# A change to a kernel

A Trainium2 kernel in raw Bass. Each change is traced through the code before it is run; then its result is given, and at the end why.

## The inputs

From the reference program:

~~~python
D_MODEL = 2048
BATCH = 1
SEQ = 256
DEPTH = 1
N_MIXERS = 3
D_FF = 4 * D_MODEL
D_PLE = 256
NORM_EPS = 1e-6
LN_EPS = 1e-5
NEG = -1e30
NSA_HEADS = 16
NSA_KV_HEADS = 4
NSA_HPG = NSA_HEADS // NSA_KV_HEADS
NSA_HEAD_DIM = D_MODEL // NSA_HEADS
NSA_CMP_LEN = 32
NSA_CMP_STRIDE = 16
NSA_CMP_HIDDEN = NSA_HEAD_DIM
NSA_SEL_LEN = 64
NSA_SEL_TOPK = 16
NSA_SEL_LOCAL = 2
NSA_WINDOW = 512
NSA_Q_BLOCK = 32
NSA_FORCE = 1e9
NSA_IN_WIDTH = NSA_HEADS * NSA_HEAD_DIM + 6 * NSA_KV_HEADS * NSA_HEAD_DIM + 3 * NSA_HEADS
CONV_WIDTH = 31
CONV_INNER = D_MODEL
GLA_HEADS = 4
GLA_DK = D_MODEL // 2 // GLA_HEADS
GLA_DV = D_MODEL // GLA_HEADS
GLA_GATE_RANK = 16
GLA_GATE_NORM = 16.0
GLA_CHUNK = 64
GLA_IN_WIDTH = 2 * GLA_HEADS * GLA_DK + 2 * GLA_HEADS * GLA_DV + GLA_GATE_RANK
MIX_WIDTH = D_MODEL
BLOCK = 128
EPS = 1e-6
SWA_HEADS = 16
SWA_KV_HEADS = 2
SWA_HEAD_DIM = 64
SWA_GROUP = SWA_HEADS // SWA_KV_HEADS
WINDOW = 128
REL_BUCKETS = 32
REL_MAX_DIST = 128
MLA_HEADS = 8
def setup_inputs(seed=0):
    out = dict(first_inputs(seed))
    for name, value in second_inputs(seed + 1).items():
        if name != "x":
            out[name + "_2"] = value
    return out
def setup_inputs(seed=0):
    import zlib
    import numpy as np
    out = dict(_drawn_inputs(seed))
    spreads = {}
    factors = {'norm_mix': 8.0,
     'norm_ffn': 3.435,
     'norm_ple': 200.0,
     'norm_final': 2.675,
     'nsa_cmp_pos_k': 8.0,
     'nsa_cmp_pos_v': 8.0,
     'b_mod_2': 3.643,
     'attn_norm_g_2': 8.0,
     'swa_sinks_2': 26.67,
     'rel_bias_2': 3.228,
     'mla_q_norm_g_2': 8.0,
     'mla_kv_norm_g_2': 8.0,
     'mlp_norm_g_2': 6.149,
     'final_norm_g_2': 21.9}
    for name, (base, spread) in spreads.items():
        noise = np.random.default_rng([zlib.crc32(name.encode()), seed]).standard_normal(out[name].shape)
        drawn = base * np.exp(spread * noise) if base else spread * noise
        out[name] = __import__('jax').numpy.asarray(drawn.astype(out[name].dtype))
    for name, factor in factors.items():
        out[name] = (out[name] * factor).astype(out[name].dtype)
    return out
~~~

## The kernel

This version passes the check below. Parts that the changes do not touch are left out, as marked.

~~~python
from contextlib import ExitStack, contextmanager
import concourse.bass as bass
from concourse import mybir
import numpy as np
F32 = mybir.dt.float32
F32R = mybir.dt.float32r
BF16 = mybir.dt.bfloat16
ALU = mybir.AluOpType
ACT = mybir.ActivationFunctionType
AX = mybir.AxisListType
P = 128
S = 256
D = 2048
T = S // P
KC = D // P
BANKS = KC // 2
NW = 512
NG = D // NW
# ... lines 19 to 22 left out
NSA_HEADS, NSA_G, DH = 16, 4, 128
HPG = NSA_HEADS // NSA_G
CMP_LEN, CMP_STRIDE = 32, 16
N_CMP = (S - CMP_LEN) // CMP_STRIDE + 1
CPAD = 32
SWA_HEADS, SWA_KV, SWA_D, WINDOW, BUCKETS = 16, 2, 64, 128, 32
MLA_HEADS, Q_RANK, KV_RANK, NOPE, ROPE, VD = 8, 384, 128, 128, 64, 128
QK = NOPE + ROPE
GT = 3 * P
# ... lines 32 to 35 left out
PARTS = 4
ROWS = P // PARTS
# ... lines 38 to 40 left out
    def at(self, sem, ahead=0):
        v = self.n.get(sem, 0) + ahead
        return self.reg * self.per[sem] + v if self.reg is not None and self.per.get(sem) else v
    def next(self, sem, k=1):
        self.n[sem] = self.n.get(sem, 0) + k
        return self.at(sem)
@contextmanager
def loop(engine, counts, trips, per):
    before = dict(counts.n)
# ... lines 50 to 57 left out
def program(nc, a):
    with ExitStack() as ctx:
# ... lines 60 to 88 left out
        G = area(16384)
        U = area(43008)
# ... lines 91 to 98 left out
        vcmp = place("vcmp", [P, NSA_HEADS, DH], at=G)
        cprob = place("cprob", [P, T, NSA_HEADS, CPAD], at=G + 8192)
        cprobT = place("cprobT", [P, NSA_G, S], at=G + 12288)
# ... lines 102 to 105 left out
        vtok = place("vtok", [P, 2, T, NW], at=U + 32768)
        xn = place("xn", [P, T, D], at=U)
# ... lines 108 to 130 left out
        ident = place("ident", [P, P])
# ... lines 132 to 144 left out
        norm = place("norm", [P, 3, 4])
        affine = place("affine", [P, KC])
# ... lines 147 to 151 left out
        COL = dict(mix=0, ffn=16, ple=32, attn=48, mlp=64, q=80, kv=83, b=P, k=P + 96, v=2 * P, c=2 * P + CMP_LEN)
# ... lines 153 to 155 left out
        tmp = place("tmp", [P, 2, S], at=work)
        ps = ctx.enter_context(nc.psum_tensor("ps", [P, 8, 512], F32))
        modrow = place("modrow", [6 * KC, P], at=work + 4096)
        rows_scratch = nc.dram_tensor("modulation_rows", [6 * KC, P], F32).ap()
        scratch = nc.dram_tensor("bias_by_distance", [SWA_HEADS, 2, GT], F32R).ap()
        def sem(name):
            return ctx.enter_context(nc.semaphore(name))
        landed = [sem(f"landed{i}") for i in range(SLOTS)]
        upper_ready, lower_ready, step_used = sem("upper_ready"), sem("lower_ready"), sem("step_used")
        direct_used = sem("direct_used")
        half_copied, evacuated = sem("half_copied"), sem("evacuated")
# ... lines 167 to 173 left out
        rows_turned, cols_ready, c_sigmoid, c_ready = sem("rows_turned"), sem("cols_ready"), sem("c_sigmoid"), sem("c_ready")
        bias_placed, bias_sum, bias_table, bias_stored = sem("bias_placed"), sem("bias_sum"), sem("bias_table"), sem("bias_stored")
        h_ready, squares, squares_v, mean_ready = sem("h_ready"), sem("squares"), sem("squares_v"), sem("mean_ready")
# ... lines 177 to 182 stand in the diff
        scaled_a, scaled_v, turned, x_upper, x_ready = sem("scaled_a"), sem("scaled_v"), sem("turned"), sem("x_upper"), sem("x_ready")
        mod_cols = sem("mod_cols")
        gain_landed, p_landed, p_turned, p_upper, p_ready = sem("gain_landed"), sem("p_landed"), sem("p_turned"), sem("p_upper"), sem("p_ready")
# ... lines 186 to 189 left out
        cmp_out, cmp_stored = sem("cmp_out"), sem("cmp_stored")
# ... lines 191 to 194 left out
        c_scores, c_shifted, c_exp, c_scaled, c_turned, c_prob = sem("c_scores"), sem("c_shifted"), sem("c_exp"), sem("c_scaled"), sem("c_turned"), sem("c_prob")
        scores, bias_ready, exps, prob_ready = sem("scores"), sem("bias_ready"), sem("exps"), sem("prob_ready")
# ... lines 197 to 202 stand in the diff
        v_stored = sem("v_stored")
        pads_ready, krope_ready, kv_done = sem("pads_ready"), sem("krope_ready"), sem("kv_done")
# ... lines 205 to 225 left out
            return [(0, 2, 0, n), (2, 2, 0, n)]
        def gate_view(t, g, branch):
            return gates[:, t, :].rearrange("p (h b) -> p h b", b=3)[:, HPG * g:HPG * g + HPG, branch]
        NSA_JOBS = [("nsa", g, b) for g in range(NSA_G) for b in range(2)]
        LATE_JOBS = [("swa", i, 0) for i in range(4)] + [("mla", i, 0) for i in range(2)]
        def banks_of(kind):
            return (3, 0) if kind == "nsa" else (0, 3)
        def late_place(kind, j):
            return (1 + j // 2, j % 2) if kind == "nsa" else (1 + j % 2, j // 2)
        def late_scores(sb, kind):
# ... lines 236 to 241 left out
        def _(sp):
# ... lines 243 to 249 left out
            def unit(src, K, N, frees=(lower_ready, 2)):
# ... lines 251 to 255 left out
                sp.dma_start(dst, src).then_inc(landed[slot], 16)
            def mod_unit(row, col):
# ... lines 258 to 261 left out
                src = w_mod[row, col].rearrange("(m b) (q n) -> b q m n", b=ROWS, q=PARTS)
                for m in range(PARTS):
                    sp.dma_start(modraw[:, slot, m * NW:(m + 1) * NW], src[:, :, m, :]).then_inc(mod_landed[slot], 16)
# ... lines 265 to 362 left out
        def _(pool):
            c = Counts()
            def link(op):
                op.then_inc(pool_step, 1)
                pool.wait_ge(pool_step, c.next(pool_step))
# ... lines 368 to 414 left out
            for i in range(4):
                for part in range(2):
                    src = bass.AP(scratch.tensor, (8 * i + part) * GT, [[1, P], [2 * GT, 4], [1, 2 * P]])
                    pool.dma_start(toes[:, part, i], src).then_inc(toe_landed[i], 16)
            pool.wait_ge(pv_done, len(NSA_JOBS) + 4)
            for m, gain in ((2, gain1), (5, gain2)):
                src = bass.AP(rows_scratch.tensor, m * D, [[0, P], [1, D]])
# ... lines 422 to 425 left out
        def _(act):
            c = Counts()
            st = dict(unit=0, step=0)
            def link(op):
                op.then_inc(act_step, 1)
                act.wait_ge(act_step, c.next(act_step))
            def split(K, N, spec, first):
# ... lines 433 to 443 left out
                src = slot_view(raw, slot, K, N)[:, k0:k0 + nk, n0:n0 + nn]
# ... lines 445 to 456 left out
            def group_summed(ahead):
                act.wait_ge(step_used, c.at("steps", -ahead))
            def none(ahead):
                c.next("groups")
            def copy_half(parity):
                def f(ahead):
                    group_summed(ahead)
                    act.wait_ge(evacuated, c.at("groups"))
                    nc.scalar.activation(half[:], ps[:, 4 * parity:4 * parity + 4, S:2 * S],
                                         ACT.Copy).then_inc(half_copied, 1)
                    c.next("groups")
                return f
            def first_half(ahead):
                group_summed(ahead)
                nc.scalar.activation(half[:], ps[:, 0:4, S:2 * S], ACT.Copy).then_inc(half_copied, 1)
                c.next("groups")
            def upper_hidden(g):
                def f(ahead):
                    act.wait_ge(squared, c.next(squared))
                    nc.scalar.activation(hidden[:, 4 * g:4 * g + 4, 0, :], summed[:],
                                         ACT.Copy).then_inc(hidden_upper, 1)
# ... lines 478 to 483 left out
            def squares_ahead(load_roots=True):
                if load_roots:
                    link(nc.scalar.activation(norm[:, 1, 2:3], eps[:, 0:1], ACT.Sqrt))
                if st_groups():
                    act.wait_ge(evacuated, c.at("groups"))
                for i, (o, n) in enumerate(PIECES[:-1]):
                    square(0, i, o, n, act_step)
            def root():
                act.wait_ge(mean_ready, c.next(mean_ready))
                nc.scalar.activation(norm[:, 1, 0:2], norm[:, 0, 0:2], ACT.Sqrt, bias=eps[:, 0:1],
                                     scale=1.0 / D).then_inc(rms_ready, 1)
# ... lines 495 to 499 left out
            def root_of(t):
                act.wait_ge(mean_ready, c.next(mean_ready))
                nc.scalar.activation(norm[:, 1, t:t + 1], norm[:, 0, t:t + 1], ACT.Sqrt, bias=eps[:, 0:1],
                                     scale=1.0 / D).then_inc(rms_ready, 1)
                c.next(rstd_ready)
            def square_sum(g):
                def f(ahead):
                    act.wait_ge(evacuated, c.at("groups"))
                    square(0, g, g * NW, NW, h_squared)
                return f
            def square_gained(g):
                def f(ahead):
                    act.wait_ge(gained, g + 1)
                    square(0, g, g * NW, NW, act_step, sumsq2)
                    if g == NG - 2:
                        square(1, g, g * NW, NW, act_step, sumsq2)
                return f
            def roots_of_both():
                act.wait_ge(mean_ready, c.next(mean_ready))
                nc.scalar.activation(norm[:, 1, 0:2], norm[:, 0, 0:2], ACT.Sqrt, bias=eps[:, 1:2], scale=1.0 / D)
                nc.scalar.activation(norm[:, 1, 2:4], norm[:, 0, 2:4], ACT.Sqrt, bias=eps[:, 0:1],
                                     scale=1.0 / D).then_inc(rms_ready, 1)
                c.next(rstd_ready)
            def rescale(norms):
                for t in range(T):
                    if t:
                        act.wait_ge(scaled_v, 4 * norms)
                    nc.scalar.activation(h[:, t, :], h[:, t, :], ACT.Copy,
                                         scale=norm[:, 2, 2 + t:3 + t]).then_inc(h_rescaled, 1)
            def to_features(gain, shift=None, ahead=SLOTS, behind_scales=None, behind=None):
                if not behind:
                    act.wait_ge(rstd_ready, c.at(rstd_ready))
                b0 = 4 * ((st_groups() + 1) % 2)
                def scale(q):
                    nc.scalar.activation(xn[:, 0, q * NW:(q + 1) * NW], h[:, 0, q * NW:(q + 1) * NW], ACT.Copy,
                                         scale=norm[:, 2, 0:1]).then_inc(scaled_a, 1)
                if not behind:
                    scale(0)
                    scale(1)
                if behind_scales:
                    behind_scales()
                for b in range(BANKS):
                    if b in (1, 3) and not behind:
                        scale((b + 3) // 2)
# ... lines 544 to 551 stand in the diff
                            op = nc.scalar.activation(xs[:, k, 0, :], src, ACT.Identity, scale=gain[:, k:k + 1],
                                                      bias=shift[:, k:k + 1])
                    op.then_inc(x_upper, 1)
# ... lines 555 to 560 left out
            def all_evacuated():
                act.wait_ge(evacuated, c.at("groups"))
# ... lines 563 to 565 left out
            link(nc.scalar.activation(norm[:, 1, 2:3], eps[:, 0:1], ACT.Sigmoid))
# ... lines 567 to 569 left out
            def tile_squares(t, half_):
                def f():
                    if t == 0:
                        if half_ == 0:
                            act.wait_ge(x_first, 16)
                        for i in range(2):
                            act.wait_ge(x_landed[2 * half_ + i], 16)
                    o = half_ * 2 * NW
                    nc.scalar.activation(summed[:].rearrange("p a s -> p (a s)"), h[:, t, o:o + 2 * NW], ACT.Square,
                                         accum_out=sumsq[:, t, half_:half_ + 1]).then_inc(in_squares, 1)
                    act.wait_ge(in_squares, c.next(in_squares))
# ... lines 581 to 596 left out
                def f(ahead):
                    act.wait_ge(hidden_folded, i + 1)
                    nc.scalar.activation(csig[:], ps[:, 2, P:P + NSA_G * N_CMP], ACT.Sigmoid).then_inc(cmp_sigmoid, 1)
                return f
            def hidden_copy(i):
                def f(ahead):
                    act.wait_ge(layer_used, 2 * i + 2)
                    nc.scalar.activation(hsum[:], ps[:, 2, 0:P], ACT.Copy).then_inc(hidden_copied, 1)
                return f
            def gates_half(ahead):
                group_summed(ahead)
                nc.scalar.activation(gsum[:, 0, :], ps[0:48, 4, S:2 * S], ACT.Copy).then_inc(gate_half, 1)
# ... lines 609 to 615 left out
            def scores_out(ahead):
                act.wait_ge(bias_stored, 16)
                act.wait_ge(c_rows, 1)
                nc.scalar.activation(crows[:].rearrange("p u n -> p (u n)"), ps[:, 6:8, :].rearrange("p b n -> p (b n)"),
                                     ACT.Copy).then_inc(c_copied, 1)
            def pause(ahead):
                pass
            group([hidden_copy(0), gates_half, hidden_sigmoid(0), gates_sigmoid, pause, scores_out])
            hidden_copy(1)(0)
            hidden_sigmoid(1)(0)
# ... lines 626 to 637 stand in the diff
                    act.wait_ge(bias_ready, c.next(bias_ready))
                    for j in range(HPG):
                        if kind == "swa" and j == 1:
# ... lines 641 to 645 left out
                        b, half_ = late_place(kind, j)
                        src = ps[:, sb, P * j:P * j + P] if t == 0 else ps[:, sb + b, S * half_:S * half_ + S]
                        o = P * HPG * t + w * j
                        col = HPG * t + j
                        op = nc.scalar.activation(prob[:, n % 2, o:o + w], src, ACT.Exp,
                                                  bias=stat[:, 1, n % 2, col:col + 1], scale=scale,
                                                  accum_out=stat[:, 2, n % 2, col:col + 1])
                    op.then_inc(exps, 1)
            def job_turned(n, kind):
# ... lines 655 to 658 left out
                nc.scalar.activation(probT[:, n % 2, :], ps[:, tb:tb + 3, :].rearrange("p b n -> p (b n)"),
                                     ACT.Copy).then_inc(probT_ready, 1)
# ... lines 661 to 667 left out
            def attention(jobs, base, scale_of, after_first=None, ahead_of_last=0):
                for n in range(len(jobs) + 2):
# ... lines 670 to 680 left out
                    if n >= 2:
                        part = mix_parts(jobs, n - 2, base)
                        if part:
                            k, m, src = part
                            act.wait_ge(pv_done, base + n - 1)
                            nc.scalar.activation(xs[:, k:k + m, 0, :], src, ACT.Copy).then_inc(mix_upper, 1)
# ... lines 687 to 690 left out
            def pin_upper(ahead):
                act.wait_ge(p_turned, 1)
                nc.scalar.activation(pin[:, :, 0, :], ps[:, 2, :].rearrange("p (k s) -> p k s", s=S),
                                     ACT.Copy).then_inc(p_upper, 1)
# ... lines 695 to 697 left out
            def upper_pair(b, bank):
                act.wait_ge(turned, c.next(turned))
                for k in (2 * b, 2 * b + 1):
                    op = nc.scalar.activation(xs[:, k, 0, :], ps[:, bank, S * (k % 2):S * (k % 2) + S], ACT.Copy,
                                              scale=vcol[:, COL["ffn"] + k:COL["ffn"] + k + 1])
                op.then_inc(x_upper, 1)
            def tile_squares(t, half_):
                o = half_ * 2 * NW
                nc.scalar.activation(summed[:].rearrange("p a s -> p (a s)"), h[:, t, o:o + 2 * NW], ACT.Square,
                                     accum_out=sumsq[:, t, half_:half_ + 1]).then_inc(row_squares, 1)
                act.wait_ge(row_squares, c.next(row_squares))
            def raw_features():
                for s in range(8):
                    split(4, NW, std_steps(NW)[s % 2], s % 2 == 0)
                    if s == 2:
                        none(0)
                        bank = 4 * (st_groups() % 2) + 2
# ... lines 715 to 762 left out
                def f(ahead):
                    group_summed(ahead)
                    act.wait_ge(evacuated, c.at("groups"))
                    b = 4 * (c.n["groups"] % 2)
                    nc.scalar.activation(half[:].rearrange("p (t a) s -> p t (a s)", t=T), ps[:, b:b + 2, :],
                                         ACT.Sigmoid).then_inc(ple_gate, 1)
                    c.next("groups")
# ... lines 770 to 802 left out
            def latent_roots(ahead):
                act.wait_ge(lat_squares, 1)
                nc.scalar.activation(norm[:, 1, 0:2], norm[:, 0, 0:2], ACT.Sqrt, bias=eps[:, 0:1], scale=1.0 / Q_RANK)
                nc.scalar.activation(norm[:, 1, 2:4], norm[:, 0, 2:4], ACT.Sqrt, bias=eps[:, 0:1],
                                     scale=1.0 / KV_RANK).then_inc(lat_rms, 1)
            def latent_upper(ahead):
                for k in range(4):
                    act.wait_ge(lat_turned, k // 2 + 1)
                    dst = cqs[:, k, 0, :] if k < 3 else ckvs[:, 0, 0, :]
                    op = nc.scalar.activation(dst, ps[:, 2 + k // 2, S * (k % 2):S * (k % 2) + S], ACT.Copy,
                                              scale=vcol[:, COL["q"] + k:COL["q"] + k + 1])
# ... lines 814 to 880 left out
        def _(dve):
            c = Counts()
            st = dict(unit=0, step=0, mod=0)
            def link(op):
                op.then_inc(dve_step, 1)
                dve.wait_ge(dve_step, c.next(dve_step))
            def split(K, N, spec, first):
# ... lines 888 to 891 left out
                src = slot_view(raw, slot, K, N)[:, k0:k0 + nk, n0:n0 + nn]
# ... lines 893 to 933 left out
            def group_summed(ahead):
                dve.wait_ge(step_used, c.at("steps", -ahead))
            def done(op):
                op.then_inc(evacuated, 1)
                c.next("groups")
            def own_before():
                if c.n.get("groups", 0):
                    dve.wait_ge(evacuated, c.at("groups"))
            def columns_out(parity, dst):
                def f(ahead):
                    dve.wait_ge(half_copied, c.next(half_copied))
                    done(nc.vector.tensor_tensor(dst, ps[:, 4 * parity:4 * parity + 4, 0:S], half[:], ALU.add))
                return f
            def square(parity):
                def f(ahead):
                    dve.wait_ge(half_copied, c.next(half_copied))
                    done(nc.vector.tensor_tensor(summed[:], ps[:, 4 * parity:4 * parity + 4, 0:S], half[:], ALU.add))
                    own_before()
                    nc.vector.scalar_tensor_tensor(summed[:], summed[:], 0.0, summed[:], ALU.max,
                                                   ALU.mult).then_inc(squared, 1)
                return f
            def lower_hidden(g):
                def f(ahead):
                    dve.wait_ge(hidden_upper, c.next(hidden_upper))
                    nc.vector.tensor_tensor(hidden[:, 4 * g:4 * g + 4, 1, :], summed[:],
                                            hidden[:, 4 * g:4 * g + 4, 0, :], ALU.subtract).then_inc(hidden_ready, 1)
# ... lines 960 to 963 left out
                def f(ahead):
                    group_summed(ahead)
                    hv = h[:, :, g * NW:(g + 1) * NW]
                    own_before()
                    if row_scale is not None:
                        for t in range(T):
                            op = nc.vector.scalar_tensor_tensor(hv[:, t], ps[:, 4 * parity + t, :], row_scale[:, t:t + 1], hv[:, t],
                                                                ALU.mult, ALU.add)
                        done(op)
                        return
                    if gain is None:
                        done(nc.vector.tensor_tensor(hv, rows_of(parity), hv, ALU.add))
                        return
                    gv = gain[:, g * NW:(g + 1) * NW].unsqueeze(1).to_broadcast([P, T, NW])
                    sv = half[:].rearrange("p (t a) s -> p t (a s)", t=T)
                    link(nc.vector.tensor_tensor(sv, rows_of(parity), gv, ALU.mult))
                    done(nc.vector.tensor_tensor(hv, sv, hv, ALU.add))
                return f
            def copy_rows(parity, dst):
                def f(ahead):
                    group_summed(ahead)
                    done(nc.vector.tensor_copy(dst, rows_of(parity)[:, :, 0:dst.shape[-1]]))
                return f
            def square_piece(i, junk, sem_):
                o, n = PIECES[i]
                v = h[:, 1, o:o + n]
                nc.vector.tensor_tensor_reduce(junk[:, 0:n], v, v, 1.0, 0.0, ALU.mult, ALU.add,
# ... lines 991 to 997 left out
            def mean(pieces):
                dve.wait_ge(squares, c.next(squares))
                nc.vector.tensor_reduce(norm[:, 0, 0:2], sumsq[:, :, 0:pieces], AX.X, ALU.add).then_inc(mean_ready, 1)
                dve.wait_ge(rms_ready, c.next(rms_ready))
                nc.vector.reciprocal(norm[:, 2, 0:2], norm[:, 1, 0:2]).then_inc(rstd_ready, 1)
# ... lines 1003 to 1007 left out
            def scale_tile(shift=None, gain=None):
                for q in range(4):
                    nc.vector.tensor_scalar(xn[:, 1, q * NW:(q + 1) * NW], h[:, 1, q * NW:(q + 1) * NW],
                                            norm[:, 2, 1:2], None, ALU.mult).then_inc(scaled_v, 1)
                if shift is not None:
                    nc.vector.scalar_tensor_tensor(affine[:], shift[1], 1.0, gain, ALU.add, ALU.mult).then_inc(mod_cols, 1)
# ... lines 1014 to 1031 stand in the diff
                    if shift is not None:
                        dve.wait_ge(x_ready, c.at(x_ready, b + 1))
                    if b >= ahead:
# ... lines 1035 to 1037 left out
                    if mods is not None and b in mods:
                        add_mod(mods[b])
                c.next(x_ready, BANKS)
            def mean_of(t):
                nc.vector.tensor_reduce(norm[:, 0, t:t + 1], sumsq[:, t, 0:len(PIECES)], AX.X, ALU.add).then_inc(mean_ready, 1)
                dve.wait_ge(rms_ready, c.next(rms_ready))
                nc.vector.reciprocal(norm[:, 2, t:t + 1], norm[:, 1, t:t + 1]).then_inc(rstd_ready, 1)
                dve.wait_ge(rstd_ready, c.next(rstd_ready))
            def final_norm(gain, bank):
# ... lines 1047 to 1052 left out
                for t in range(T):
# ... lines 1054 to 1059 left out
                    nc.vector.tensor_tensor(hv, sv, hv, ALU.add).then_inc(tile_added, 1)
# ... lines 1061 to 1067 left out
                    nc.vector.tensor_scalar(h[:, t, o1:o], h[:, t, o1:o], norm[:, 2, t:t + 1], None, ALU.mult).then_inc(out_v, 1)
# ... lines 1069 to 1081 left out
            def input_factor(ahead):
                dve.wait_ge(in_squares, 2 * T)
                nc.vector.tensor_reduce(norm[:, 0, 0:2], sumsq[:, :, 0:2], AX.X, ALU.add).then_inc(mean_ready, 1)
# ... lines 1085 to 1102 left out
            def bias_table_out():
                dve.wait_ge(bias_flipped, 1)
                dve.wait_ge(bias_placed, 1)
                src = ps[0:SWA_HEADS, 4, P:2 * P]
                nc.vector.tensor_copy(table[:, 1, P:2 * P], src).then_inc(bias_upper, 1)
# ... lines 1108 to 1110 left out
                def f(ahead):
                    dst = heads[:, bass.ds(i * 4, 4), :]
                    columns_out(parity, dst)(ahead)
                    factored(i)
# ... lines 1115 to 1122 left out
            def values_out(dst):
                def f(ahead):
                    group_summed(ahead)
                    for t in range(T):
                        op = nc.vector.tensor_scalar(dst[:, t], ps[:, t, :], norm[:, 2, t:t + 1], None, ALU.mult)
                    done(op)
                return f
# ... lines 1130 to 1136 left out
                def f(ahead):
                    own_before()
                    link(nc.vector.memset(what, 0.0))
# ... lines 1140 to 1143 left out
            def blocks(i, half_):
                def f(ahead):
                    src = heads[:, 16 + 4 * i:20 + 4 * i, :].rearrange("p g (m b) -> p g m b", b=CMP_STRIDE)
                    dst = blk[:, CMP_STRIDE * half_:CMP_STRIDE * (half_ + 1), 0:NSA_G * N_CMP].rearrange("p l (g n) -> p g n l", n=N_CMP)
                    o = COL["kv"[i]] + CMP_STRIDE * half_
                    for g in range(NSA_G):
                        op = nc.vector.tensor_tensor(dst[:, g], src[:, g, half_:half_ + N_CMP],
                                                     vcol[:, o:o + CMP_STRIDE].unsqueeze(1).to_broadcast([P, N_CMP, CMP_STRIDE]),
                                                     ALU.add)
                    if half_:
                        op.then_inc(blk_ready, 1)
                return f
            def hidden_silu(i):
                def f(ahead):
                    dve.wait_ge(cmp_sigmoid, i + 1)
                    nc.vector.tensor_tensor(hid[:, :, 3 * CPAD:3 * CPAD + N_CMP],
                                            ps[:, 2, P:P + NSA_G * N_CMP].rearrange("p (g n) -> p g n", n=N_CMP),
                                            csig[:], ALU.mult).then_inc(hid_ready, 1)
                return f
            def keys_out(ahead):
                dve.wait_ge(direct_used, 1)
                nc.vector.tensor_copy(kcmp[:].rearrange("p g n -> p (g n)"), ps[:, 3, 0:P]).then_inc(cmp_stored, 1)
# ... lines 1166 to 1170 left out
            values_out(vtok[:, 0])(1)
            def gates_sum(ahead):
                dve.wait_ge(gate_half, 1)
                done(nc.vector.tensor_tensor(gsum[:, 1, :], ps[0:48, 4, 0:S], gsum[:, 0, :], ALU.add))
# ... lines 1175 to 1180 left out
            for t in range(T):
                for j in range(HPG):
                    src = ps[:, 6 + t, P * j:P * j + P].rearrange("p (g n) -> p g n", n=CPAD)[:, :, 0:N_CMP]
                    dst = cprob[:, t].rearrange("p (g j) n -> p g j n", g=NSA_G)[:, :, j, 0:N_CMP]
                    op = nc.vector.scalar_tensor_tensor(
                        dst, src, DH ** -0.5, cmask[:, 0, t].unsqueeze(1).to_broadcast([P, NSA_G, N_CMP]), ALU.mult, ALU.add)
            link(op)
            link(nc.vector.tensor_reduce(cstat[:, 0, :], flat, AX.X, ALU.max))
# ... lines 1189 to 1195 stand in the diff
                link(nc.vector.reciprocal(cstat[:, 2, :], cstat[:, 1, :]))
                dve.wait_ge(gate_ready, 1)
                dve.wait_ge(bias_stored, 16)
# ... lines 1199 to 1201 left out
                for t in range(T):
                    op = nc.vector.tensor_tensor(cprob[:, t, :, 0:N_CMP], cprob[:, t, :, 0:N_CMP],
                                                 cmask[:, 1, t].unsqueeze(1).to_broadcast([P, NSA_HEADS, N_CMP]), ALU.mult)
# ... lines 1205 to 1221 stand in the diff
                    return
                dve.wait_ge(mix_upper, c.next(mix_upper))
                if kind == "swa":
                    k, w, src = 2 * i, 2, ps[:, 6 + i % 2, :].rearrange("p (c s) -> p c s", s=S)
                else:
                    k, w = (4 * i if kind == "nsa" else 8 + 4 * i), 4
                    src = ps[:, 6:8, :].rearrange("p b (c s) -> p (b c) s", s=S)
                nc.vector.tensor_tensor(xs[:, k:k + w, 1, :], src, xs[:, k:k + w, 0, :],
                                        ALU.subtract).then_inc(mix_ready, 1)
            SCORE_SCALE = {"nsa": DH ** -0.5, "swa": 1.0, "mla": QK ** -0.5}
            def maxima(job, m, t):
# ... lines 1233 to 1235 left out
                src = ps[:, sb, :].rearrange("p (h k) -> p h k", k=P) if t == 0 else late_scores(sb, kind)
                top = stat[:, 0, par, HPG * t:HPG * t + HPG]
                tops = top if t == 0 or kind == "nsa" else top.rearrange("p (c b) -> p c b", b=2)
                link(nc.vector.tensor_reduce(tops, src, AX.X, ALU.max))
                minus = stat[:, 1, par, HPG * t:HPG * t + HPG]
                if kind == "swa":
# ... lines 1242 to 1244 left out
                    nc.vector.tensor_tensor(stat[:, 4, par, HPG * t:HPG * t + HPG], sinks[:, heads_], minus,
                                            ALU.add).then_inc(sink_ready, 1)
# ... lines 1247 to 1314 left out
            def raw_features(p0, mods):
                bank = 4 * ((p0 + NG - 1) % 2) + 2
# ... lines 1317 to 1397 left out
                def f(ahead):
                    sv, hv = half[:].rearrange("p (t a) s -> p t (a s)", t=T), h[:, :, g * NW:(g + 1) * NW]
                    dve.wait_ge(ple_gate, c.next(ple_gate))
                    link(nc.vector.tensor_tensor(sv, sv, embed[:, :, g * NW:(g + 1) * NW], ALU.mult))
                    done(nc.vector.tensor_tensor(hv, sv, hv, ALU.add))
# ... lines 1403 to 1409 left out
                def f(ahead):
                    own_before()
                    square_sums(g, sumsq)
                    dve.wait_ge(gain_landed, 16)
                    dve.wait_ge(h_squared, g + 1)
                    hv = h[:, :, g * NW:(g + 1) * NW]
                    nc.vector.tensor_tensor(hv, hv, gainrow[:, g * NW:(g + 1) * NW].unsqueeze(1).to_broadcast([P, T, NW]),
                                            ALU.mult).then_inc(gained, 1)
                    if g < NG - 2:
                        dve.wait_ge(gained, g + 1)
                        square_sums(g, sumsq2)
# ... lines 1421 to 1459 left out
                def f(ahead):
                    dve.wait_ge(half_copied, c.next(half_copied))
                    done(nc.vector.tensor_tensor(dst, ps[:, 4 * parity:4 * parity + 4, 0:S], half[:], ALU.add))
                    own_before()
                    link(nc.vector.tensor_scalar(dst, dst, SWA_D ** -0.5, None, ALU.mult))
# ... lines 1465 to 1471 left out
                def f(ahead):
                    if t == 0:
                        copy_rows(1 - p0, tok[:, :, NW:832])(ahead)
                        own_before()
                    for i, (o, n) in enumerate(LATENTS):
                        op = nc.vector.tensor_tensor_reduce(half_flat[:, 0:n], tok[:, t, o:o + n], tok[:, t, o:o + n], 1.0, 0.0,
                                                            ALU.mult, ALU.add, norm[:, 0, 2 * i + t:2 * i + t + 1])
                        if t and i:
                            op.then_inc(lat_squares, 1)
                            dve.wait_ge(lat_squares, 1)
                        else:
                            link(op)
# ... lines 1484 to 1556 left out
            shift = (modcol[:, 3, :], modcol[:, 4, :])
# ... lines 1558 to 1563 left out
        def _(pe):
# ... lines 1565 to 1637 left out
            def group_raw(form, x):
                p = st["par"] = (st["par"] + 1) % 2
                b0 = 4 * (1 - p)
                c.next("groups")
                def turn(b):
                    if b == 0:
                        pe.wait_ge(x_first, 16)
                    else:
                        pe.wait_ge(x_landed[b // 2], 16)
                    for k in (2 * b, 2 * b + 1):
                        for t in range(T):
                            o = S * (k % 2) + t * P
                            op = nc.tensor.transpose(ps[:, b0 + b % 4, o:o + P], h[:, t, k * P:(k + 1) * P], ident[:])
                    op.then_inc(turned, 1)
                turn(0)
                keep_running(4)
                turn(1)
                turn_c()
                keep_running(1)
                for s in range(8):
                    pe.wait_ge(x_ready, s + 1)
# ... lines 1659 to 1662 left out
                    for b in (2, 3) if s == 0 else (s + 3,) if s < 5 else ():
                        turn(b)
            def group_turned(form, norms, filler=None):
                p = st["par"] = (st["par"] + 1) % 2
                b0 = 4 * (1 - p)
                if filler is None:
                    if c.n.get("groups", 0):
# ... lines 1670 to 1683 stand in the diff
                if filler:
                    filler()
                    c.next("groups")
                for s in range(8):
                    pe.wait_ge(x_ready, BANKS * norms + s + 1)
# ... lines 1689 to 1694 stand in the diff
                pe.wait_ge(evacuated, c.at("groups", before))
                for i in range(PARTS):
                    op = nc.tensor.transpose(ps[:, 2, i * P:(i + 1) * P], modacc[:, i * P:(i + 1) * P], ident[:])
                op.then_inc(mod_summed, 1)
            def keep_running(count):
                for _ in range(count):
                    mm(ps[:, 3, 0:P], flip[:], ident[:], start=True, stop=True)
# ... lines 1702 to 1704 left out
            nc.tensor.transpose(ps[:, 1, 0:KC], vrow[0:KC, 0, :], ident[0:KC, 0:KC]).then_inc(mix_turned, 1)
            def turn_c():
                pe.wait_ge(c_spread, 1)
                nc.tensor.transpose(ps[:, 6, 0:PARTS * KC], vrow[0:PARTS * KC, 4, :],
                                    ident[0:PARTS * KC, 0:PARTS * KC]).then_inc(c_turned_in, 1)
            def turn_vectors():
                pe.wait_ge(wide_ready, 1)
                pe.wait_ge(evacuated, 1)
                for t in range(T):
                    op = nc.tensor.transpose(ps[:, 1, t * P:(t + 1) * P], rstd_wide[:, t, :], ident[:])
                op.then_inc(wide_turned, 1)
                pe.wait_ge(rows_landed, 16 * 9)
                for j, n in ((0, 84), (1, P), (2, CMP_LEN)):
                    op = nc.tensor.transpose(ps[:, 0, j * P:j * P + n], vrow[0:n, j, :], ident[0:n, 0:n])
# ... lines 1719 to 1746 left out
            def fold_hidden(i):
                def f():
                    pe.wait_ge(hidden_copied, i + 1)
                    out = ps[:, 2, P:P + NSA_G * N_CMP]
                    mm(out, hsum[:], ident[:, 0:NSA_G * N_CMP], start=True, stop=False)
                    mm(out, hsum[:], ident[:, 64:64 + NSA_G * N_CMP], start=False, stop=True).then_inc(hidden_folded, 1)
                return f
            def compressed_keys():
# ... lines 1755 to 1757 left out
                mm(ps[:, 3, 0:P], w, hid[:, :, 3 * CPAD:4 * CPAD], start=True, stop=True).then_inc(direct_used, 1)
            def compressed_scores():
                pe.wait_ge(cmp_stored, 1)
# ... lines 1761 to 1793 left out
            def compressed_values():
                pe.wait_ge(c_shifted, 1)
                w = second_w[:, 1, :]
                pe.wait_ge(hid_ready, 2)
                for g in range(NSA_G):
                    if g == 2:
                        pe.wait_ge(evacuated, c.at("groups"))
                    for j in range(HPG):
                        op = mm(ps[:, (6, 7, 0, 1)[g], j * DH:(j + 1) * DH], hid[:, g, (3 - j) * CPAD:(7 - j) * CPAD], w,
                                start=True, stop=True)
                    if g % 2:
                        op.then_inc(direct_used, 1)
            def score(n, kind, i, b):
# ... lines 1807 to 1809 left out
                for t in range(T):
# ... lines 1811 to 1813 left out
                    if n == len(NSA_JOBS) and t == 1:
                        pe.wait_ge(evacuated, c.at("groups"))
                    outs = []
                    for j in range(HPG):
                        bank, half_ = late_place(kind, j)
# ... lines 1819 to 1857 left out
                    op.then_inc(scores, 1)
            def turn_probs(n, kind):
                tb = banks_of(kind)[1]
# ... lines 1861 to 1866 stand in the diff
                    nc.tensor.transpose(ps[:, bank, o:o + P], p[:, P * j:P * j + P], ident[:])
                    nc.tensor.transpose(ps[:, bank, o + P:o + S], p[:, 512 + S * j:512 + S * j + P], ident[:])
                    op = nc.tensor.transpose(ps[:, tb + 2, P * j:P * j + P], p[:, 512 + S * j + P:512 + S * j + S], ident[:])
# ... lines 1870 to 1875 stand in the diff
                    c.next(mix_ready)
                for j in range(HPG):
                    hh = HPG * i + j
# ... lines 1879 to 1883 left out
                    else:
                        out = ps[:, 6 + j // 2, S * (j % 2):S * (j % 2) + S]
                        first = j % 2 == 0 and not b
                        v = [vtok[:, b, kt, i * DH:(i + 1) * DH] if kind == "nsa" else vb[:, kt, hh, :] for kt in range(T)]
                    if kind == "nsa" and not b:
                        mm(out, vcmp[:, hh, :], cprobT[:, i, :], start=first, stop=False, skip_group_check=True)
# ... lines 1890 to 1905 left out
            def product_behind(jobs, base, ready_at, second_at, also={}):
# ... lines 1907 to 1914 left out
                    turn_probs(base + last, jobs[last][0])
                def behind_second():
                    mix(base + last, *jobs[last])
# ... lines 1918 to 1930 stand in the diff
                pe.wait_ge(p_landed, 16)
                for k in range(2):
                    for t in range(T):
                        o = S * k + t * P
                        op = nc.tensor.transpose(ps[:, 2, o:o + P], prow[:, t, k * P:(k + 1) * P], ident[:])
# ... lines 1936 to 1941 left out
            def turn_raw(b):
                def f():
                    pe.wait_ge(evacuated, last_out if b >= 6 else last_out - 1 if b >= 4 else last_out - 2)
                    if b >= 2:
                        pe.wait_ge(x_ready, BANKS + b - 1)
                    for k in (2 * b, 2 * b + 1):
                        for t in range(T):
                            o = S * (k % 2) + t * P
                            op = nc.tensor.transpose(ps[:, raw_bank + b % 2, o:o + P], h[:, t, k * P:(k + 1) * P], ident[:])
                    op.then_inc(turned, 1)
                return f
            def features_ready(s):
                pe.wait_ge(x_ready, BANKS + s + 1)
# ... lines 1955 to 1994 left out
            def last_embed():
                pe.wait_ge(evacuated, ffn_groups + 2)
                embed_group(q0 + 2)
            pe.wait_ge(evacuated, ffn_groups - 1)
# ... lines 1999 to 2002 left out
            pe.wait_ge(evacuated, ffn_groups)
# ... lines 2004 to 2110 left out
def shape_constants():
    half_ = ROPE // 2
# ... lines 2113 to 2136 left out
~~~

## The check

Each version is built for the chip and then run in the instruction-level simulator with its race detector on. The run must end, and the outputs must be finite and agree with the reference within bounds. A version can fail by a data race, a semaphore race, a deadlock, NaN or inf, wrong values, a read of memory that it has not written, or a refusal by the build. The simulator fills memory that was never written with NaN and refuses most reads of bytes that still belong to an earlier tile. The race detector takes semaphore waits and drains, with what follows from them, as order. Queue order serves between TensorE's matmuls and transposes, except in the row-tile case below; on another engine it does not order a compute instruction's write after an earlier compute instruction's read, whatever the distance. It also counts as data races, when nothing orders them, two engines on one PSUM bank and 32-partition quadrant, reads included; two matmuls from different row tiles of one tiling mode into one bank and quadrant; and two Pool instructions in which different Q7 cores both read or both write the same 16 partitions, the cores being counted from each operand's start partition. A wait on an engine's compute instruction covers its earlier compute instructions. Most reads of SBUF or PSUM bytes last written under another tensor's name are refused, padding included.

## Change 1, to the kernel above

~~~diff
--- before.py
+++ after.py
@@ -177,6 +177,7 @@
         rms_ready, rstd_ready = sem("rms_ready"), sem("rstd_ready")
         h_squared, gained, h_rescaled = sem("h_squared"), sem("gained"), sem("h_rescaled")
         row_squares, row_scales = sem("row_squares"), sem("row_scales")
+        first_upper, first_shifted = sem("first_upper"), sem("first_shifted")
         tile_summed, embed_out = sem("tile_summed"), sem("embed_out")
         tile_done, tile_added, early_squares, pregained = sem("tile_done"), sem("tile_added"), sem("early_squares"), sem("pregained")
         out_a, out_v = sem("out_a"), sem("out_v")
@@ -197,6 +198,7 @@
         prob_turned, probT_ready, mixed, mix_upper, mix_ready = sem("prob_turned"), sem("probT_ready"), sem("mixed"), sem("mix_upper"), sem("mix_ready")
         bias_column, bias_flipped, bias_upper = sem("bias_column"), sem("bias_flipped"), sem("bias_upper")
         sink_ready, kn_first = sem("sink_ready"), sem("kn_first")
+        values_stored = sem("values_stored")
         toe_landed = [sem(f"toe_landed{i}") for i in range(4)]
         sink_gap = sem("sink_gap")
         lat_squares, lat_rms, lat_scaled, lat_turned, lat_upper, lat_ready = sem("lat_squares"), sem("lat_rms"), sem("lat_scaled"), sem("lat_turned"), sem("lat_upper"), sem("lat_ready")
@@ -544,8 +546,14 @@
                     if b == 0 and shift is not None:
                         act.wait_ge(mod_cols, c.next(mod_cols))
                     act.wait_ge(turned, c.next(turned))
+                    if b == 1 and shift is not None:
+                        act.wait_ge(first_shifted, c.next(first_shifted))
                     for k in (2 * b, 2 * b + 1):
-                        src = ps[:, b0 + b % 4, S * (k % 2):S * (k % 2) + S]
+                        bank, half_ = (b % 4, k % 2) if shift is None or b >= 2 else (k % 2, k // 2)
+                        src = ps[:, b0 + bank, S * half_:S * half_ + S]
+                        if k == 1 and shift is not None:
+                            op.then_inc(first_upper, 1)
+                            act.wait_ge(first_shifted, c.next(first_shifted))
                         if shift is None:
                             op = nc.scalar.activation(xs[:, k, 0, :], src, ACT.Copy, scale=gain[:, k:k + 1])
                         else:
@@ -626,12 +634,19 @@
             direct_units()
             for _ in range(3):
                 none(0)
+            group_summed(0)
+            for t in range(T):
+                op = nc.scalar.activation(vtok[:, 1, t, :], ps[:, t, :], ACT.Copy, scale=norm[:, 2, t:t + 1])
+            op.then_inc(evacuated, 1)
             act.wait_ge(c_shifted, 1)
             cp = cprob[:].rearrange("p t h n -> p (t h) n")[:, :, 0:N_CMP]
             nc.scalar.activation(cp, cp, ACT.Exp).then_inc(c_exp, 1)
             def compressed_turned():
+                act.wait_ge(direct_used, 3)
+                nc.scalar.activation(vcmp[:, 8:16, :].rearrange("p h n -> p (h n)"), ps[:, 0:2, :].rearrange("p b n -> p (b n)"),
+                                     ACT.Copy).then_inc(values_stored, 1)
                 act.wait_ge(c_turned, 1)
-                nc.scalar.activation(cprobT[:].rearrange("p g s -> p (g s)"), ps[:, 1:3, :].rearrange("p b n -> p (b n)"),
+                nc.scalar.activation(cprobT[:].rearrange("p g s -> p (g s)"), ps[:, 6:8, :].rearrange("p b n -> p (b n)"),
                                      ACT.Copy).then_inc(c_prob, 1)
             def job_exps(n, kind, scale):
                 for t in range(T):
@@ -1014,18 +1029,30 @@
                     dve.wait_ge(mod_cols, c.next(mod_cols))
             def to_features(gain, shift=None, ahead=SLOTS - 1, mods=None, behind=None):
                 b0 = 4 * ((c.n.get("groups", 0) + 1) % 2)
+                def shifted(k, bank, half_):
+                    return nc.vector.tensor_scalar(tmp[:, k % 2, :], ps[:, b0 + bank, S * half_:S * half_ + S], affine[:, k:k + 1],
+                                                   shift[0][:, k:k + 1], ALU.mult, ALU.add)
                 for b in range(BANKS):
-                    dve.wait_ge(x_upper, c.next(x_upper))
-                    for k in (2 * b, 2 * b + 1):
-                        src = ps[:, b0 + b % 4, S * (k % 2):S * (k % 2) + S]
-                        if shift is None:
+                    if shift is None:
+                        dve.wait_ge(x_upper, c.next(x_upper))
+                        for k in (2 * b, 2 * b + 1):
+                            src = ps[:, b0 + b % 4, S * (k % 2):S * (k % 2) + S]
                             op = nc.vector.scalar_tensor_tensor(xs[:, k, 1, :], src, gain[:, k:k + 1], xs[:, k, 0, :],
                                                                 ALU.mult, ALU.subtract)
-                        else:
-                            op = nc.vector.tensor_scalar(tmp[:, k % 2, :], src, affine[:, k:k + 1],
-                                                         shift[0][:, k:k + 1], ALU.mult, ALU.add)
+                    elif b == 0:
+                        dve.wait_ge(turned, c.at(x_ready, 1))
+                        shifted(1, 1, 0).then_inc(first_shifted, 1)
+                        dve.wait_ge(first_upper, c.next(first_upper))
+                        shifted(0, 0, 0).then_inc(first_shifted, 1)
+                        dve.wait_ge(first_shifted, c.next(first_shifted, 2))
+                        dve.wait_ge(x_upper, c.next(x_upper))
+                    else:
+                        dve.wait_ge(x_upper, c.next(x_upper))
+                        for k in (2 * b, 2 * b + 1):
+                            bank, half_ = (k % 2, k // 2) if b == 1 else (b % 4, k % 2)
+                            op = shifted(k, bank, half_)
+                        link(op)
                     if shift is not None:
-                        link(op)
                         op = nc.vector.tensor_tensor(xs[:, 2 * b:2 * b + 2, 1, :], tmp[:], xs[:, 2 * b:2 * b + 2, 0, :],
                                                      ALU.subtract)
                     op.then_inc(x_ready, 1)
@@ -1189,7 +1216,7 @@
             nc.vector.tensor_tensor(flat, flat, cstat[:, 0, :].unsqueeze(2).to_broadcast([P, T * NSA_HEADS, N_CMP]),
                                     ALU.subtract).then_inc(c_shifted, 1)
             hidden_silu(1)(0)
-            values_out(vtok[:, 1])(0)
+            c.next("groups")
             def compressed_probs():
                 dve.wait_ge(c_exp, 1)
                 link(nc.vector.tensor_reduce(cstat[:, 1, :], flat, AX.X, ALU.add))
@@ -1205,17 +1232,13 @@
                 link(op)
                 nc.vector.tensor_tensor(flat, flat, cstat[:, 2, :].unsqueeze(2).to_broadcast([P, T * NSA_HEADS, N_CMP]),
                                         ALU.mult).then_inc(c_scaled, 1)
-            def compressed_values(i):
-                def f():
-                    b = 6 * (1 - i)
-                    dve.wait_ge(direct_used, 1 + i + 1)
-                    nc.vector.tensor_copy(vcmp[:, 8 * i:8 * i + 8, :].rearrange("p h n -> p (h n)"),
-                                          ps[:, b:b + 2, :].rearrange("p b n -> p (b n)")).then_inc(cmp_stored, 1)
-                return f
+            def compressed_values():
+                dve.wait_ge(direct_used, 2)
+                nc.vector.tensor_copy(vcmp[:, 0:8, :].rearrange("p h n -> p (h n)"),
+                                      ps[:, 6:8, :].rearrange("p b n -> p (b n)")).then_inc(cmp_stored, 1)
             def both_ahead():
                 compressed_probs()
-                compressed_values(0)()
-                compressed_values(1)()
+                compressed_values()
             def mix_lower(jobs, n):
                 kind, i, b = jobs[n]
                 if kind == "nsa" and not b:
@@ -1670,14 +1693,16 @@
                         pe.wait_ge(evacuated, c.at("groups"))
                     c.next("groups")
                 scaled = 4 * (norms - 2)
+                crossed = norms >= 3
                 def turn(b):
                     if b % 2 == 0:
                         pe.wait_ge(scaled_a, scaled + b // 2 + 1)
                         pe.wait_ge(scaled_v, scaled + b // 2 + 1)
                     for k in (2 * b, 2 * b + 1):
                         for t in range(T):
-                            o = S * (k % 2) + t * P
-                            op = nc.tensor.transpose(ps[:, b0 + b % 4, o:o + P], xn[:, t, k * P:(k + 1) * P], ident[:])
+                            bank, half_ = (k % 2, k // 2) if crossed and b < 2 else (b % 4, k % 2)
+                            o = S * half_ + t * P
+                            op = nc.tensor.transpose(ps[:, b0 + bank, o:o + P], xn[:, t, k * P:(k + 1) * P], ident[:])
                     op.then_inc(turned, 1)
                 for b in range(4):
                     turn(b)
@@ -1689,6 +1714,8 @@
                     up, low = step(2, NW)
                     form(xs, p, s, up, low).then_inc(step_used, 1)
                     if s + 4 < BANKS:
+                        if crossed and s == 0:
+                            pe.wait_ge(x_ready, BANKS * norms + 2)
                         turn(s + 4)
             def sum_mod(wait, before=-1):
                 pe.wait_ge(mod_added, wait)
@@ -1861,6 +1888,8 @@
                 pe.wait_ge(prob_ready, n + 1)
                 if n:
                     pe.wait_ge(probT_ready, n)
+                else:
+                    pe.wait_ge(values_stored, 1)
                 for j in range(HPG):
                     bank, o = tb + j // 2, S * (j % 2)
                     p = prob[:, n % 2, :]
@@ -1870,6 +1899,8 @@
                 op.then_inc(prob_turned, 1)
             def mix(n, kind, i, b):
                 pe.wait_ge(probT_ready, n + 1)
+                if n == 0:
+                    pe.wait_ge(c_prob, 1)
                 if kind != "nsa" or not b:
                     if c.n.get(mix_ready, 0):
                         pe.wait_ge(mix_ready, c.at(mix_ready, -1 if kind == "swa" and i else 0))
@@ -1918,13 +1949,12 @@
                 group(tokens, xs, ready=ready, between={0: behind_first, second_at: behind_second, **also})
             def turn_compressed():
                 pe.wait_ge(c_scaled, 1)
-                pe.wait_ge(cmp_stored, 3)
+                pe.wait_ge(cmp_stored, 2)
                 for g in range(NSA_G):
                     for t in range(T):
-                        op = nc.tensor.transpose(ps[:, 1 + g // 2, S * (g % 2) + P * t:S * (g % 2) + P * t + P],
+                        op = nc.tensor.transpose(ps[:, 6 + g // 2, S * (g % 2) + P * t:S * (g % 2) + P * t + P],
                                                  cprob[:, t, HPG * g:HPG * g + HPG, :].rearrange("p h n -> p (h n)"), ident[:])
                 op.then_inc(c_turned, 1)
-                pe.wait_ge(c_prob, 1)
             pe.wait_ge(gate_ready, 1)
             attention(NSA_JOBS, 0, compressed_values, turn_compressed)
             def turn_inputs():
~~~

### Trace

1. The hunks, in order.
- Semaphores `first_upper`, `first_shifted`, `values_stored` are added.
- ACT `to_features`: with `shift`, k = 0..3 read bank `b0 + k%2`, half `k//2`; handshakes with DVE.
- ACT takes over the `vtok[:, 1]` evacuation (banks 0, 1; `evacuated`), the `vcmp[:, 8:16]` copy (banks 0, 1; `values_stored`), and reads `cprobT` from banks 6:8.
- DVE `to_features`: the same crossed layout, special b == 0, `tmp`.
- DVE drops `values_out(vtok[:, 1])` for `c.next("groups")`.
- DVE keeps only the `vcmp[:, 0:8]` copy, so `cmp_stored` ends at 2.
- PE `group_turned`: crossed layout when `norms >= 3`; extra `x_ready` wait before `turn(4)`.
- PE `turn_probs(0)` waits `values_stored`; `mix(0)` waits `c_prob`.
- PE `turn_compressed` waits `cmp_stored` 2, writes banks 6, 7, loses the `c_prob` wait.

2. Crossed layout on PE, banks relative to `b0`. `turn(0)`: k=0 to bank 0 half 0, k=1 to bank 1 half 0. `turn(1)`: k=2 to bank 0 half 1, k=3 to bank 1 half 1. ACT and DVE use the same map. Whether `norms >= 3` coincides with `shift is not None` is decided in left-out lines.

3. Does `turn(1)` collide with the readers of b = 0? `for b in range(4): turn(b)` issues `turn(1)` straight after `turn(0)`, and `if b % 2 == 0:` gives odd b no wait. `turn(0)` ends with `turned` +1. ACT at b = 0 has `act.wait_ge(turned, c.next(turned))`, which is met by `turn(0)` alone, and then reads bank 0, columns 0:256. DVE has `dve.wait_ge(turned, c.at(x_ready, 1))`, the value of `turn(0)` if the two counts run level, and reads bank 1, columns 0:256. Meanwhile `turn(1)` writes columns 256:512 of banks 0 and 1 on all 128 partitions.

Read before write: `turn(1)` waits on nothing from ACT's or DVE's b = 0 work; the first `x_ready` wait on PE comes after the four turns. Write before read: this would need `turned` at base + 2, or a semaphore that follows from it. ACT's other wait at b = 0 ahead of its k = 0 read is `mod_cols`, which DVE increments in `scale_tile` after the `scaled_v` increments, with no PE wait. ACT's `scale(0)`, `scale(1)` precede. `behind_scales` and `behind` are left out, and for the printed function neither is shown to wait on `turned`. Before the change `turn(b)` owned bank b, so one `turned` count freed one bank; now one count frees only half of two banks. The Trainium skill, page "PSUM — Partial Sum Buffer", states that two engines on one bank and quadrant collide even at disjoint columns. The accesses are unordered: a PSUM bank conflict, PE against ACT on bank 0 and PE against DVE on bank 1.

4. The ACT–DVE handshake at b = 0. ACT k=0 reads bank 0 and increments `first_upper`; DVE reads bank 1 and makes `first_shifted` 1. ACT waits 1, reads bank 1, increments `x_upper`. DVE waits `first_upper`, reads bank 0, `first_shifted` 2, waits its own 2 before reading `tmp`. ACT b = 1 waits 2 before reading bank 0, and k=3 on bank 1 follows DVE's bank 1 read by the same wait. Both counters advance 2 per call, all increments from DVE in order. No cycle appears. `op` at k == 1 is the k=0 activation, which carries one increment only.

5. DVE's `turned` value `c.at(x_ready, 1)`: `turned` and `x_ready` each advance `BANKS` = 8 per feature pass in `group_raw` and `group_turned`; `turn_raw` pairs likewise by `BANKS + b - 1`. So it equals ACT's first value, confirming step 3. `tmp` reuse at b = 1 is closed by `dve.wait_ge(x_ready, c.at(x_ready, b + 1))`; `affine` is covered by DVE's `mod_cols` wait.

6. `turn(4)` writes bank 0, which b = 1 also reads. The new `pe.wait_ge(x_ready, BANKS * norms + 2)` covers DVE's b = 1, which followed `x_upper` for ACT's reads. `turn(5)` on bank 1 runs at s = 1 under the same value. Closed.

7. `vtok[:, 1]` on ACT. `group_summed(0)` waits `step_used` as the DVE version did; ACT's step count rests on left-out lines. `evacuated` now has two incrementing engines. Could the count be met out of order? DVE's previous `done` is `gates_sum` or a later group in left-out lines. ACT here has no `evacuated` wait, but `gates_sigmoid` presumably follows the gate sum; that function is left out, so the order is not settled on the page. PE's `pe.wait_ge(evacuated, c.at("groups"))` at g == 2 needs all increments and still protects banks 0, 1. A semaphore race is possible, unproven. The scale `norm[:, 2, t]` is written by DVE; ACT's covering wait is in left-out lines.

8. `vcmp[:, 8:16]` on ACT. `direct_used` is 1 after the keys, 2 after g = 1 (banks 6, 7), 3 after g = 3 (banks 0, 1); the wait for 3 is right. `turn_probs(0)` with `tb` = 0 writes banks 0, 1, 2 after `values_stored` 1, which also covers the read of `vcmp` in `mix`. PE's `compressed_values` must not stand behind a PE wait for what ACT does after this wait; the calling order in `attention` is left out, but the old `cmp_stored` 3 wait put it before `turn_compressed`.

9. Banks 6, 7. DVE copies them after `direct_used` 2, making `cmp_stored` 2 (`keys_out` gave 1). `turn_compressed` waits 2, writes, ACT reads after `c_turned`, and `mix(0)` writes 6, 7 and reads `cprobT` after `c_prob` 1. NSA scores use banks 3, 4, 5 and turns use 0..2, so dropping the old `c_prob` wait exposes nothing else. Every new operand is a ScalarE read of PSUM into SBUF under the same names, with 1024 elements on both sides.

10. Weighing. The compressed-attention part closes on printed lines except the order of the two engines' `evacuated` increments, which comes earlier in the run but is only possible. The crossed `turn(1)` against the b = 0 reads has no ordering on any schedule, whenever the crossed path runs. The forecast is a data race on PSUM banks `b0` and `b0 + 1`.

Verdict before the run: it fails with a data race (chance of passing: 14 in 100).

### Result

The version failed with a data race.

~~~text
PsumBankConflict: PSUM bank conflict (core 0): DVE READ(ps) and the earlier PE WRITE(ps) both use PSUM bank 1, partitions 0-31, and nothing orders them: the earlier instruction is PE instruction #6166 and engine DVE is only synchronized with PE instructions through #6162.
Prior Instruction I-13324 :  PE Matmult out=[dt.float32@ps_set+896:[[4096, 128], [1, 128]]] in=[dt.float32@ident_102_set:[[128, 128], [1, 128]], dt.float32@xn_78_set+2432:[[4096, 128], [1, 128]]] start_tensor_calc=True stop_tensor_calc=True is_transpose=True tile_size=(128, 128) tile_position=(0, 0)  update:S[turned]++1
Current Instruction I-5969 : DVE TensorScalarPtr wait:S[turned]>=25 out=[dt.float32@tmp_126_set+256:[[512, 128], [1, 256]]] in=[dt.float32@ps_set+512:[[4096, 128], [1, 256]], dt.float32@affine_117_set+1:[[16, 128], [1, 1]], dt.float32@modcol_109_set+1:[[96, 128], [1, 1]]] op0=AluOpType.mult reverse0=False op1=AluOpType.add reverse1=False apply_transpose=False is_tensor_scalar_addr=False is_scalar_tensor_tensor=False is_tensor_tensor_scan=False negate_second_output=False  update:S[first_shifted]++1
~~~

## Trying a fix

Step 3 found this: DVE, waiting `turned` >= 25, reads `ps` bank 1 at 512, while PE #6166, a `turn(1)` transpose, writes 896 there, past #6162. Both b = 0 readers must wait for the second count; ACT has the same slip on bank 0.

~~~diff
--- before.py
+++ after.py
@@ -547,4 +547,6 @@
                         act.wait_ge(mod_cols, c.next(mod_cols))
                     act.wait_ge(turned, c.next(turned))
+                    if b == 0 and shift is not None:
+                        act.wait_ge(turned, c.at(turned, 1))
                     if b == 1 and shift is not None:
                         act.wait_ge(first_shifted, c.next(first_shifted))
@@ -1041,5 +1043,5 @@
                                                                 ALU.mult, ALU.subtract)
                     elif b == 0:
-                        dve.wait_ge(turned, c.at(x_ready, 1))
+                        dve.wait_ge(turned, c.at(x_ready, 2))
                         shifted(1, 1, 0).then_inc(first_shifted, 1)
                         dve.wait_ge(first_upper, c.next(first_upper))
~~~

Count 26 is posted by the last transpose of `turn(1)`, so both readers follow every write into the two crossed banks. `turn(1)` waits on neither reader and needs no later `scale`, so no cycle arises; `turn(4)` already waits for b = 1. The compressed attention precedes this pass and raised no message. What remains is the later shifted pass, whose left-out lines could hide a mismatch of layout or another unordered access. Chance of passing: 83 in 100.

The patched version passed the check.

The pass confirms that the second `turned` count, for both readers, removes the conflict; neither hunk was run alone, nor the patched version on a chip. It cures the fault and keeps the crossed layout. The b = 0 reads can no longer overlap `turn(1)`. "Both b = 0 readers must wait for the second count" is too strong: PE could instead post the first count only after `turn(1)`, or hold `turn(1)` until the b = 0 reads are done. "Every write into the two crossed banks" holds for `turn(0)` and `turn(1)` only: `turn(4)` and `turn(5)` write those banks later, behind the new `x_ready` wait. That the attention precedes this pass rests on left-out lines.

## Why change 1 failed

The deciding rule comes from the Trainium skill, page "PSUM — Partial Sum Buffer": the accesses of two engines must be kept apart by bank and 32-partition quadrant, not by address. Before the change, the bank index `b % 4` kept the four leading turns in separate banks, so one count was enough for a reader.

On a chip, harm comes when the accesses overlap: `PSUM_COLLISION`, status 1004, mostly wrong reads.

The trace in hindsight. The forecast made before the run was right, and step 3 decided it. Its bank 0 pair with ACT follows from the same code but is not in the message. In step 4, "Both counters advance 2 per call" holds only for the two engines' counts of `first_shifted`; the semaphore `first_upper` advances by 1 per call, from ACT. Step 9 is false in "Every new operand is a ScalarE read" with "1024 elements on both sides": each `vtok[:, 1, t, :]` copy moves 512 per partition, and `shifted` is a VectorE read of 256. Steps 2, 5, 7 and 8 rested on left-out lines, so step 10 says too much in "closes on printed lines except" one order: steps 7 and 8 had also left open ACT's step count, its wait for `norm` and the calling order in `attention`. The wait value 25 confirms step 5 and fits `norms` = 3, the doubt of step 2. The two-engine `evacuated` increments of step 7 stand unchanged in the patched version, so the check accepts them.

To carry over. When a change remaps TensorE outputs across PSUM banks, list the banks written by each group that increments the semaphore, and check that a reader's wait value covers every write into its bank and quadrant that no wait holds back until after the read, whatever the columns.
